# A change to a kernel

A Trainium2 kernel in raw Bass. Each change is traced through the code before it is run; then its result is given, and at the end why.

## The inputs

From the reference program:

~~~python
D_MODEL = 1024
BATCH = 1
SEQ = 128
DEPTH = 2
DEC_BATCH = 1
DEC_SEQ = 256
PAST_LEN = 128
GRID_W = 64
N_MIXERS = 2
N_A_LAYERS = (DEPTH + 1) // 2
N_B_LAYERS = DEPTH // 2
A_HEAD_DIM = 64
A_HEADS = D_MODEL // A_HEAD_DIM
A_KV_HEADS = 4
B_HEAD_DIM = 64
B_HEADS = D_MODEL // (2 * B_HEAD_DIM)
N_EXPERTS = 16
N_GROUPS = 4
EXPERTS_PER_GROUP = N_EXPERTS // N_GROUPS
TOP_K = 2
D_EXPERT = 512
N_MOD = 6
ROPE_THETA = 10000.0
Q_BLOCK = 128
EPS = 1e-6
kernel_name = 'hybrid_diffusion_gqa_diffattn_grouped_moe_step'
_drawn_inputs = setup_inputs
def setup_inputs(seed: int = 0) -> dict:
    key = jax.random.key(seed)
    ks = jax.random.split(key, 32)
    f32 = jnp.float32
    nrm = lambda k, shape, s: jax.random.normal(k, shape, f32) * s
    D = D_MODEL
    return {
        'x_prompt': nrm(ks[0], (BATCH, SEQ, D), 1.0),
        'x_sample': nrm(ks[1], (DEC_BATCH, DEC_SEQ, D), 1.0),
        'cache_k_a': nrm(ks[2], (DEC_BATCH, N_A_LAYERS, PAST_LEN, A_KV_HEADS, A_HEAD_DIM), 1.0),
        'cache_v_a': nrm(ks[3], (DEC_BATCH, N_A_LAYERS, PAST_LEN, A_KV_HEADS, A_HEAD_DIM), 1.0),
        'cache_k_b': nrm(ks[4], (DEC_BATCH, N_B_LAYERS, PAST_LEN, B_HEADS, 2, B_HEAD_DIM), 1.0),
        'cache_v_b': nrm(ks[5], (DEC_BATCH, N_B_LAYERS, PAST_LEN, B_HEADS, 2 * B_HEAD_DIM), 1.0),
        'c': nrm(ks[6], (DEC_BATCH, D), 1.0),
        'c_ctx': nrm(ks[7], (D,), 1.0),
        'w_mod': nrm(ks[8], (DEPTH, D, N_MOD * D), 0.5 * D ** -0.5),
        'b_mod': nrm(ks[9], (DEPTH, N_MOD * D), 0.02),
        'g_attn': 1.0 + nrm(ks[10], (DEPTH, D), 0.02),
        'g_ffn': 1.0 + nrm(ks[11], (DEPTH, D), 0.02),
        'w_qkv_a': nrm(ks[12], (N_A_LAYERS, D, (A_HEADS + 2 * A_KV_HEADS) * A_HEAD_DIM), D ** -0.5),
        'w_o_a': nrm(ks[13], (N_A_LAYERS, A_HEADS * A_HEAD_DIM, D), (A_HEADS * A_HEAD_DIM) ** -0.5),
        'g_q_a': 1.0 + nrm(ks[14], (N_A_LAYERS, A_HEAD_DIM), 0.02),
        'g_k_a': 1.0 + nrm(ks[15], (N_A_LAYERS, A_HEAD_DIM), 0.02),
        'w_qkv_b': nrm(ks[16], (N_B_LAYERS, D, 3 * D), D ** -0.5),
        'w_o_b': nrm(ks[17], (N_B_LAYERS, D, D), D ** -0.5),
        'lam_q1': nrm(ks[18], (N_B_LAYERS, B_HEAD_DIM), 0.1),
        'lam_k1': nrm(ks[19], (N_B_LAYERS, B_HEAD_DIM), 0.1),
        'lam_q2': nrm(ks[20], (N_B_LAYERS, B_HEAD_DIM), 0.1),
        'lam_k2': nrm(ks[21], (N_B_LAYERS, B_HEAD_DIM), 0.1),
        'g_sub_b': 1.0 + nrm(ks[22], (N_B_LAYERS, 2 * B_HEAD_DIM), 0.02),
        'w_router': nrm(ks[23], (D, N_EXPERTS), D ** -0.5),
        'b_router': nrm(ks[24], (N_EXPERTS,), 0.01),
        'w_gate': nrm(ks[25], (DEPTH, N_EXPERTS, D, D_EXPERT), D ** -0.5),
        'w_up': nrm(ks[26], (DEPTH, N_EXPERTS, D, D_EXPERT), D ** -0.5),
        'w_down': nrm(ks[27], (DEPTH, N_EXPERTS, D_EXPERT, D), D_EXPERT ** -0.5),
        'g_final': 1.0 + nrm(ks[28], (D,), 0.02),
    }
def setup_inputs(seed=0):
    import zlib
    import numpy as np
    out = dict(_drawn_inputs(seed))
    spreads = {}
    factors = {'g_attn': 2.943,
     'g_q_a': 8.0,
     'g_k_a': 3.014,
     'lam_q2': 2.893,
     'lam_k2': 2.685,
     'g_sub_b': 25.651,
     'g_final': 7.495,
     'cache_k_a': 8.0,
     'cache_v_a': 8.0,
     'cache_k_b': 8.0,
     'cache_v_b': 8.0}
    for name, (base, spread) in spreads.items():
        noise = np.random.default_rng([zlib.crc32(name.encode()), seed]).standard_normal(out[name].shape)
        drawn = base * np.exp(spread * noise) if base else spread * noise
        out[name] = __import__('jax').numpy.asarray(drawn.astype(out[name].dtype))
    for name, factor in factors.items():
        out[name] = (out[name] * factor).astype(out[name].dtype)
    return out
~~~

## The kernel

This version passes the check below. Parts that the changes do not touch are left out, as marked.

~~~python
from contextlib import ExitStack
import numpy as np
import concourse.bass as bass
from concourse import mybir
F32 = mybir.dt.float32
I32 = mybir.dt.int32
ALU = mybir.AluOpType
ACT = mybir.ActivationFunctionType
X = mybir.AxisListType.X
P = 128
D = 1024
NT = 3
KC = D // P
# ... lines 14 to 16 left out
CAP = 64
# ... lines 18 to 26 left out
C_ID, C_UP, C_ONE = 0, 128, 256
C_COS, C_SIN = 384, 512
C_REVE, C_REVG, C_THR, C_IOTA = 640, 656, 660, 665
C_TOK = C_IOTA + CAP
# ... lines 31 to 34 left out
C_QK = C_B + 2 * 2 * 8
C_SUB = C_QK + 2 * 64
C_LAM = C_SUB + P
C_WR = C_LAM
# ... lines 39 to 43 left out
C_N = C_WIDE + E
RANK_AT = [0, 1, 2] + [3 + r for r in (9, 5, 3, 6, 0, 7, 2, 8, 1, 10, 4, 11, 12)]
def chunks(w):
    d, n = w.shape[-2:]
    w = w.reshape(w.shape[:-2] + (P, d // P, n // 512, 512))
    return np.ascontiguousarray(np.moveaxis(w, -2, -4)).reshape(w.shape[:-4] + (n // 512, P, d // P * 512))
def chunks_kp(w):
    d, n = w.shape[-2:]
    w = w.reshape(w.shape[:-2] + (d // P, P, n // 512, 512))
    return np.ascontiguousarray(np.moveaxis(np.moveaxis(w, -4, -3), -2, -4)).reshape(w.shape[:-4] + (n // 512, P, d // P * 512))
def params(i):
    c = shape_constants()
    def cols(v):
        return np.moveaxis(v.reshape(v.shape[:-1] + (8, P)), -1, 0).reshape(P, -1)
# ... lines 58 to 64 stand in the diff
    c[:, C_B2:C_BEFORE] = cols(i["b_mod"].reshape(2, N_MOD, D)[:, 3:5])
    return c
def shape_constants():
    c = np.zeros((P, C_N), np.float32)
    c[:, C_ID:C_ID + P] = np.eye(P)
# ... lines 70 to 89 left out
def hybrid_step_kernel(nc, t_):
    with ExitStack() as ctx:
# ... lines 92 to 94 left out
        def S(name):
            if name not in sems:
                sems[name] = ctx.enter_context(nc.semaphore(name))
            return sems[name]
# ... lines 99 to 113 left out
        def at(name, l, n):
            if name.endswith("_more"):
                return tile_sem(name, l), n
            return S(name), n + (FIRST[name] if l == 1 else 0)
# ... lines 118 to 123 left out
        gate_ffn = sb("gate_ffn", [P, 2, D])
        cf = sb("cf", [P, C_N])
        modsb = sb("modsb", [P, 12, P])
        cs = sb("cs", [P, KC, 32])
        cvec = sb("cvec", [P, 2, KC])
        colp = sb("colp", [P, 2, 2, KC])
        a1 = sb("a1", [P, 2, KC])
        rope_qk = sb("rope_qk", [P, 2, 2, 2, 64])
        small = sb("small", [P, 16])
        ss = sb("ss", [P, 64])
        rs = sb("rs", [P, 64])
        nm = sb("nm", [P, 2, 2])
        sm = sb("sm", [P, 4, 2])
        rsm = sb("rsm", [P, 4, 2])
        work = sb("work", [P, 19520])
# ... lines 139 to 142 left out
        rkm = sb("rkm", [P, E * NT])
        rkq = sb("rkq", [P, E * NT])
        rkx = sb("rkx", [P, NT])
        PS = ctx.enter_context(nc.psum_tensor("PS", [P, 8, 512], F32))
# ... lines 147 to 153 stand in the diff
        bcol2 = cf[:, C_B2:C_BEFORE].rearrange("p (l m k) -> p l m k", l=2, m=2)
        w2 = modsb[:, 4:6, :].rearrange("p v (k e) -> p v k e", k=KC)
        shifted = modsb[:, 6:8, :].rearrange("p v (k e) -> p v k e", k=KC)
        colp2 = modsb[:, 8, 0:32].rearrange("p (v m k) -> p v m k", v=2, m=2)
        a2 = modsb[:, 8, 32:48].rearrange("p (v k) -> p v k", v=2)
        cbc = modsb[:, 8, 48:80].rearrange("p (v e) -> p v e", v=2)
        ident = cf[:, C_ID:C_ID + P]
        upper = cf[:, C_UP:C_UP + P]
        ones = cf[:, C_ONE:C_ONE + P]
        W_R1, W_R2, W_R3, W_V, W_KT, W_P, W_SQ = 0, 3072, 6144, 9216, 13312, 17408, 18944
        r1 = work[:, W_R1:W_R1 + 3072]
        r2 = work[:, W_R2:W_R2 + 3072]
        r3 = work[:, W_R3:W_R3 + 3072]
        hT = r1.rearrange("p (k n) -> p k n", k=KC)
        qT = r1.rearrange("p (k n) -> p k n", k=KC)
# ... lines 169 to 171 left out
        oT = r3.rearrange("p (k n) -> p k n", k=KC)
        v = work[:, W_V:W_V + 4096].rearrange("p (t n) -> p t n", t=4)
        kc = gate_bc[:, 0, :]
        kT = work[:, W_KT:W_KT + 4096].rearrange("p (k n) -> p k n", k=KC)
        pr_ = work[:, W_P:W_P + 1536].rearrange("p (i m n) -> p i m n", i=2, m=2)
        gate_flat = gate_bc[:].rearrange("p a b -> p (a b)")
# ... lines 178 to 184 stand in the diff
        hperm = r1.rearrange("p (t n) -> p t n", t=NT)
        gbc = work[:, W_V:W_V + 1024]
        junk = [work[:, W_R2 + 1024 * t:W_R2 + 1024 * (t + 1)] for t in range(NT)]
        hTr = work[:, W_V + 1024:W_V + 3072].rearrange("p (i b n) -> p i b n", i=2, b=2)
        sbc = work[:, W_KT:W_KT + 4096].rearrange("p (v m n) -> p v m n", v=2, m=2)
        W_E, W_S = 3072, 3072 + 3 * SLOT
        xTp = gate_flat[:, 0:1024].rearrange("p (k n) -> p k n", k=KC)
        sg = gate_flat[:, 1024:1536].rearrange("p (b n) -> p b n", b=2)
        hE = gate_flat[:, 1536:2048].rearrange("p (b n) -> p b n", b=2)
        xTx = work[:, W_S:W_S + 512].rearrange("p (k n) -> p k n", k=KC)
        hTt = work[:, W_S + 512:W_S + 1024].rearrange("p (b c n) -> p b c n", b=2, c=2)
        ys = work[:, W_S + 1024:W_S + 2560].rearrange("p (b n) -> p b n", b=3)
        hotp = work[:, W_S + 2560:W_S + 2944].rearrange("p (t n) -> p t n", t=NT)
        hot1 = modsb[:, 4:7, :]
        hotx = work[:, W_S + 2944:W_S + 3136].rearrange("p (t n) -> p t n", t=NT)
        wE = [ring[:, 0:3, :], ring[:, 3:6, :], work[:, W_E:W_S].rearrange("p (m n) -> p m n", m=3)]
        yk = [ring[:, 4 + k, 0:3072].rearrange("p (t n) -> p t n", t=NT) for k in range(2)]
        wT = [xTx.rearrange("p k n -> p (k n)")[:, 0:NT * P], modsb[:].rearrange("p a b -> p (a b)")[:, D:D + NT * P]]
        JOIN = (2, 4, 6)
        gate_join = work[:, W_S + 3136:W_S + 4160].rearrange("p (v n) -> p v n", v=2)
# ... lines 205 to 235 left out
        jobs, _ = plan()
        uses = [0] * (3 * DEEP)
        place = {}
# ... lines 239 to 252 left out
        def mod_nth(l, j):
            return {1: 2, 2: 1}.get(j, j) if l == 0 else j
# ... lines 255 to 260 left out
        def _(sp):
            freed = [None] * NSLOT
            def load(kind, l, j):
                s, _ = place[(kind, l, j)]
# ... lines 265 to 267 left out
                src = {"mod": t_["w_mod"][l], "qkv": wqkv[l], "wo": wo[l]}[kind]
                if (kind, l, j) == ("qkv", 0, 0):
                    sp.dma_start(ring[:, s, 0:2048], src[j][:, 0:2048]).then_inc(w_ready[s], 16)
                    return
                sp.dma_start(ring[:, s, :], src[j]).then_inc(w_ready[s], 16)
            def part(l, i, m, half, before, e=None):
                w = (t_["w_gate"], t_["w_up"], t_["w_down"])[m]
                src = w[l, i:i + 1] if e is None else w[l, bass.ds(e, 1)]
                sp.wait_ge(*before)
                slot = 3 * (i % DEEP) + m
                to, sem = wE[i % DEEP][:, m, 2048 * half:2048 * (half + 1)], (w_second if half else w_ready)[slot]
                sp.dma_start(to, src.rearrange("a p n -> (a p) n")[:, 2048 * half:2048 * (half + 1)]).then_inc(sem, 16)
# ... lines 280 to 307 left out
            for lo, hi in ((C_ID, C_UP), (C_G, C_QK)):
                sp.dma_start(cf[:, lo:hi], t_["params"][:, lo:hi]).then_inc(S("ld_par"), 16)
            for kind, l, j, _s in jobs:
                load(kind, l, j)
                if (kind, l, j) == ("qkv", 0, 0):
                    for lo, hi in ((C_UP, C_G), (C_QK, C_N)):
                        sp.dma_start(cf[:, lo:hi], t_["params"][:, lo:hi]).then_inc(S("ld_rest"), 16)
# ... lines 315 to 327 left out
        def _(pool):
# ... lines 329 to 334 left out
            def mod_store(l):
                pool.wait_ge(S("mod_bias"), 64)
                pool.wait_ge(*at("mod_sb", l, 12))
# ... lines 338 to 340 left out
            def row_bc(dst, l, vec, m, sem):
                pool.dma_start(dst, bc(mod_d[l, vec, m * D:(m + 1) * D])).then_inc(S(sem), 16)
# ... lines 343 to 401 left out
            pool.dma_start(y_d[(E - 2) * CAP:].rearrange("r n -> (r n)").rearrange("(p c n) -> p c n", p=P, n=512),
                           zero.unsqueeze(1).to_broadcast([P, XT + 2, 512])).then_inc(S("y_cleared"), 16)
# ... lines 404 to 416 left out
            for t in range(NT):
                pool.wait_ge(S("y_ready"), t + 1)
                dst = t_["y_prompt"] if t == 0 else t_["y_sample"][P * (t - 1):P * t, :]
                pool.dma_start(dst, yk[0][:, t, :]).then_inc(S("y_out"), 16)
            pool.wait_ge(S("y_out"), 16 * NT)
        steps = [(t, pr) for t in range(NT) for pr in range(8)]
# ... lines 423 to 430 stand in the diff
            return [0] if t == 0 else [1, 2, 3]
        def kcols(t):
            return slice(0, P) if t == 0 else slice(P, 4 * P)
        QK_BANK = (1, 3, 5, 6)
# ... lines 435 to 443 left out
            return out
        @block.tensor
        def _(pe):
            def slot_ready(kind, l, j):
# ... lines 448 to 464 stand in the diff
                    pe.wait_ge(S("cols_ready"), 1)
                for j in js:
                    tr = pe.transpose(PS[:, bank, P * j:P * (j + 1)], modsb[:, j, :], ident)
                tr.then_inc(S("cols_turned"), 1)
            def norm_transposes(l, t):
                pe.wait_ge(*at("xn_ready", l, t + 1))
                for half in range(2):
                    g = 2 * t + half
                    for c in range(4):
                        tr = pe.transpose(PS[:, g, P * c:P * (c + 1)], xn[:, t, P * (4 * half + c):P * (4 * half + c + 1)], ident)
                    tr.then_inc(S("xn_turned"), 1)
            def first_projection():
                s = slot_ready("qkv", 0, 0)
                for half in range(2):
                    if half:
                        pe.wait_ge(w_second[s], 16)
                    for t in range(NT):
                        pe.wait_ge(*at("hT_act" if half else "hT_dve", 0, t + 1))
                        for k in range(4 * half, 4 * half + 4):
                            if t == 2 and k == 2:
                                turn_cols(0, 6, (1, 3))
                            mm = pe.matmul(PS[:, 2 * t, :], hT[:, k, P * t:P * (t + 1)], ring[:, s, 512 * k:512 * (k + 1)],
                                           start=(k == 0), stop=(k == KC - 1))
                        if half:
                            mm.then_inc(S("qkv_done"), 1)
# ... lines 490 to 495 left out
            def add_rows(l, t):
                pe.wait_ge(*at("r_ready", l, t + 1))
                for g in range(2):
                    mm = pe.matmul(PS[:, JOIN[t] + g, :], ident, yk[0][:, t, 512 * g:512 * (g + 1)], start=False, stop=t > 0)
                if t:
                    mm.then_inc(S("joined"), 1)
            def project(l, kind, nslots, lhs, ready, within=None, first=0):
                for j in range(first, nslots):
                    s = slot_ready(kind, l, j)
                    for t in range(NT):
# ... lines 506 to 510 left out
                        for k in range(KC):
                            if within:
                                within(j, t, k)
                            mm = pe.matmul(PS[:, 2 * t, :], lhs[:, k, P * t:P * (t + 1)], ring[:, s, 512 * k:512 * (k + 1)],
                                           start=(k == 0), stop=(k == KC - 1))
                        mm.then_inc(S(f"{kind}_done"), 1)
# ... lines 517 to 530 left out
            def qk_transposes(l):
# ... lines 532 to 534 left out
                for n, (what, b, a, cnt) in enumerate(qk_groups(l)):
# ... lines 536 to 543 left out
                    for c in range(cnt):
                        i = a + c
                        if what == "k":
                            src = kc[:, P * i:P * (i + 1)] if b == 3 else k_[:, b, P * i:P * (i + 1)]
                        else:
                            src = q[:, b, P * i:P * (i + 1)]
                        tr = pe.transpose(PS[:, QK_BANK[n % 4], P * c:P * (c + 1)], src, ident)
                    tr.then_inc(S("qk_turned"), 1)
            def scores(l, i):
                t, pr = steps[i]
                nk = P * len(blocks_of(t))
# ... lines 555 to 561 left out
                for m in range(2):
                    mm = pe.matmul(PS[:, 2 * (i % 2) + m, 0:nk], qT[64 * m:64 * m + 64, pr, P * t:P * (t + 1)],
                                   kT[64 * m:64 * m + 64, pr // 4 if l == 0 else pr, kcols(t)], start=True, stop=True)
                mm.then_inc(S("s_done"), 1)
            def turn_p(l, i):
                t, pr = steps[i]
# ... lines 568 to 573 left out
                for m in range(2 if l == 0 else 1):
                    for c in range(len(blocks_of(t))):
                        tr = pe.transpose(PS[:, pT_bank(l, i, m), P * c:P * (c + 1)], pr_[:, i % 2, m, P * c:P * (c + 1)], ident)
                tr.then_inc(S("p_turned"), 1)
            def times_v(l, i):
                t, pr = steps[i]
# ... lines 580 to 583 left out
                if i or l:
                    pe.wait_ge(*at("o_copied", l, i))
                for m in range(2 if l == 0 else 1):
                    for c, b in enumerate(bl):
                        if l == 0:
                            g = 2 * (pr // 4) + m
                            out, vals = PS[:, 6, 64 * m:64 * m + 64], v[:, b, 64 * g:64 * g + 64]
                        else:
                            out, vals = PS[:, 6, 0:P], v[:, b, P * pr:P * (pr + 1)]
                        mm = pe.matmul(out, ptt[:, i % 2, m, P * c:P * (c + 1)], vals, start=(c == 0), stop=(c == len(bl) - 1))
# ... lines 594 to 606 stand in the diff
                for g in (2 * t, 2 * t + 1):
# ... lines 608 to 614 stand in the diff
                    for u in ((0, 1), (), (2,))[t]:
                        o_transposes(l, u)
                    pe.wait_ge(*at("oT_dve", l, t + 1))
                    pe.wait_ge(*at("oT_act", l, t + 1))
                return f
            def turn_ffn(l):
                pe.wait_ge(*at("mod_sb", l, 12))
                for i in range(4):
                    tr = pe.transpose(PS[:, 7, P * i:P * (i + 1)], modsb[:, 6 + i, :], ident)
                tr.then_inc(S("cols_turned"), 1)
            def sum_shifts(l):
                pe.wait_ge(S("cols_ready"), 3 * l + 3)
                pe.matmul(PS[:, 7, 0:256], ones, shifted.rearrange("p v k e -> p (v k e)"),
                          start=True, stop=True).then_inc(S("cols_turned"), 1)
            def x_turn(l, t, sides):
                B = (1, 3) if t % 2 == 0 else (5, 7)
                for half in sides:
                    pe.wait_ge(*at("x_attn", l, NT * half + t + 1))
                    if t == 1 and half:
                        pe.wait_ge(S("cols_ready"), 3 * l + 4)
                    if t == 2:
                        pe.wait_ge(*at("hr_dve" if half else "hr_act", l, 1))
                    for c in range(4):
                        tr = pe.transpose(PS[:, B[half], P * c:P * (c + 1)],
                                          x[:, t, P * (4 * half + c):P * (4 * half + c + 1)], ident)
                    tr.then_inc(S("hr_turned"), 1)
            def logits(l, t, sides=(0, 1)):
                if t == 0:
                    pe.wait_ge(S("cols_ready"), 3 * l + 3)
                for half in sides:
                    pe.wait_ge(*at("hr_dve" if half else "hr_act", l, t + 1))
                    for k in range(4 * half, 4 * half + 4):
                        mm = pe.matmul(PS[:, 6, E * t:E * (t + 1)], hTr[:, t % 2, half, P * (k % 4):P * (k % 4 + 1)],
                                       w2[:, min(t, 1), k, :], start=(k == 0), stop=(k == KC - 1))
                    if half:
                        mm.then_inc(S("logits"), 1)
# ... lines 651 to 664 left out
            def ranks(l):
# ... lines 666 to 669 left out
                for t in range(NT):
                    mm = pe.matmul(PS[:, 4, 0:16], ones, R(16 * t, 16), start=(t == 0), stop=(t == NT - 1))
                mm.then_inc(S("ranks"), 1)
            def experts(l):
# ... lines 674 to 677 left out
                def pick_first():
                    pe.wait_ge(*at("one_hot_main", l, 1))
                    pe.wait_ge(*at("h_ready", l, NT))
                    for k in range(KC):
                        for t in range(NT):
                            mm = pe.matmul(PS[:, 0 if k < 4 else 6, P * (k % 4):P * (k % 4 + 1)], hperm[:, t, P * k:P * (k + 1)],
                                           hotp[:, t, :], start=(t == 0), stop=(t == NT - 1))
                        if k % 4 == 3:
                            mm.then_inc(S("pick_one"), 1)
                def index_pair(pair):
# ... lines 688 to 691 left out
                    for t in range(NT):
                        mm = pe.matmul(PS[:, 6, 0:1], hot[:, t, :], cf[:, C_TOK + t:C_TOK + t + 1],
                                       start=(t == 0), stop=(t == NT - 1))
                    mm.then_inc(S("idx_main"), 1)
                def turn_pair(pair):
                    pe.wait_ge(*at("idx_ready", l, pair))
                    pe.wait_ge(*at("x_rows", l, 16 * pair))
                    for k in range(KC):
                        tr = pe.transpose(PS[:, 0 if k < 4 else 6, P * (k % 4):P * (k % 4 + 1)], xrow[:, P * k:P * (k + 1)], ident)
                    tr.then_inc(S("x_picked_main"), 1)
                def pick_further(e, nth):
                    pe.wait_ge(*at("one_hot_more", l, nth + e))
                    for t in range(NT):
                        for g in range(2):
                            mm = pe.matmul(PS[CAP * g:CAP * (g + 1), 4, :], hotx[:, t, :], hperm[:, t, 512 * g:512 * (g + 1)],
                                           start=(t == 0), stop=(t == NT - 1))
                    mm.then_inc(tile_sem("x_picked_more", l), 1)
                def turn_further(nth):
                    pe.wait_ge(*at("x_row_more", l, nth))
                    for c in range(4):
                        tr = pe.transpose(PS[:, 4, P * c:P * (c + 1)], xro[:, P * c:P * (c + 1)], ident)
                    tr.then_inc(tile_sem("x_turned_more", l), 1)
# ... lines 714 to 719 left out
                def gate_up(b, e, nth, between=None):
# ... lines 721 to 725 left out
                    for k in range(KC):
# ... lines 727 to 738 left out
                        if k == 3 and not b:
                            mm.then_inc(S("gu_half"), 1)
                    mm.then_inc(tile_sem(f"gu_{tag(b)}", l), 1)
                def turn_w():
# ... lines 743 to 748 left out
                    mm.then_inc(S("w_turned"), 1)
                def join(i):
                    pe.wait_ge(*at("wT_ready", l, 1))
                    for t in range(NT):
# ... lines 753 to 758 left out
                        if i == 1 and t == 0:
                            mm.then_inc(S("joined"), 1)
# ... lines 761 to 865 left out
        def _(dve):
            chain = [0]
            def link(ins):
                chain[0] += 1
                ins.then_inc(S("dve_chain"), 1)
                dve.wait_ge(S("dve_chain"), chain[0])
            def done(ins, sem, n):
                sem = S(sem) if isinstance(sem, str) else sem
                ins.then_inc(sem, 1)
                dve.wait_ge(sem, n)
            roots = [0]
            def rstd(n, inv_n, o=0):
                roots[0] += 1
                dve.tensor_scalar(rs[:, o:o + n], ss[:, o:o + n], inv_n, EPS, ALU.mult, ALU.add).then_inc(S("var_ready"), 1)
# ... lines 880 to 883 left out
            def norm_attn(l, t):
# ... lines 885 to 887 left out
                dve.tensor_scalar(xn[:, t, :], src, rs[:, t:t + 1], None, ALU.mult).then_inc(S("xn_ready"), 1)
            def cols(l, bank, js):
# ... lines 890 to 895 left out
                for vec in range(2):
                    ins = dve.tensor_tensor(colp[:, vec, :, :].rearrange("p m (j g) -> p m j g", j=2)[:, :, j0:j1, :],
# ... lines 898 to 901 left out
                for vec in range(2):
                    ins = dve.scalar_tensor_tensor(a1[:, vec, ks], colp[:, vec, 1, ks], 1.0, gcol[:, l, ks], ALU.add, ALU.mult)
# ... lines 904 to 911 left out
            def rope_tables():
                link(dve.tensor_scalar(gqk[:, 0, :], gqk[:, 0, :], 0.125, None, ALU.mult))
                for w in range(2):
                    for t in range(2):
# ... lines 916 to 919 left out
                        o4 = rope_qk[:, w, 1, t, :].rearrange("p (r f d) -> p r f d", r=2, f=2)
                        for f in range(2):
                            ins = dve.tensor_tensor(o4[:, :, f, :], s4[:, :, f, :], g4[:, :, 1 - f, :], ALU.mult)
# ... lines 923 to 925 left out
            def rope(dst, nh, cos, sin, end=link):
# ... lines 927 to 931 left out
                for rc in range(2):
                    for f in range(2):
                        sn = sin[:, 32 * rc + 16 * f:32 * rc + 16 * f + 16]
                        ins = dve.tensor_tensor(t5[:, rc::2, f, :], s5[:, rc::2, 1 - f, :],
# ... lines 936 to 963 left out
            def evac_group(l, n, what, b, a, cnt, copy):
                src = PS[:, QK_BANK[n % 4], 0:P * cnt].rearrange("p (c n) -> p c n", c=cnt)
                dst = (kT if what == "k" else qT)[:, a:a + cnt, P * b:P * (b + 1)]
                return copy(dst, src)
# ... lines 968 to 972 left out
            def row_max(l, i):
                t, pr = steps[i]
                nk = P * len(blocks_of(t))
                dve.wait_ge(*at("s_done", l, i + 1))
                dve.tensor_reduce(nm[:, i % 2, :], PS[:, 2 * (i % 2):2 * (i % 2) + 2, 0:nk], X, ALU.max,
                                  negate=True).then_inc(S("nm_ready"), 1)
            def after_exp(l, i):
                t, pr = steps[i]
                nk = P * len(blocks_of(t))
                r = rsm[:, i % 4, :]
                dve.wait_ge(*at("p_ready", l, i + 1))
                if l == 0:
                    if i >= 4:
                        dve.wait_ge(S("o_copied"), i - 3)
# ... lines 987 to 994 stand in the diff
                t, pr = steps[i]
                nk = P * len(blocks_of(t))
                dve.wait_ge(*at("p_turned", 0, i + 1))
                if i >= 2:
                    dve.wait_ge(*at("o_done", 0, i - 1))
                dve.tensor_copy(ptt[:, i % 2, 0, 0:nk], PS[:, 4, 0:nk]).then_inc(S("pT_dve"), 1)
            def take_o(l, i):
                t, pr = steps[i]
                dve.wait_ge(*at("o_done", l, i + 1))
                if l == 0:
                    dst = q[:, t, :].rearrange("p (m f d) -> p m f d", m=2, f=2)[:, pr // 4, :, 64 * (pr % 4):64 * (pr % 4) + 64]
                    src = PS[:, 6, 0:P].rearrange("p (f d) -> p f d", f=2)
                    dve.wait_ge(S("rsm_ready"), i + 1)
# ... lines 1008 to 1028 stand in the diff
                    if i < n:
                        row_max(l, i)
                    if l == 0 and 2 <= i < n + 2:
                        take_pT(i - 2)
                    if 1 <= i <= n:
# ... lines 1034 to 1051 stand in the diff
                    dve.wait_ge(S("x_kept"), NT)
                for j in range(2):
                    if j == 1:
                        ffn_cols(l)
                        dve.wait_ge(*at("ld_rows", l, 80))
                        for vec in range(2):
                            ins = dve.scalar_tensor_tensor(sbc[:, vec, 1, :], sbc[:, vec, 1, :], 1.0, gbc, ALU.add, ALU.mult)
                        link(ins)
                    for t in range(NT):
                        n = NT * j + t
                        dve.wait_ge(*at("wo_done", l, n + 1))
                        done(dve.tensor_tensor(tmp2[:, 0:512], PS[:, 2 * t, :], gate_bc[:, min(t, 1), 512 * j:512 * (j + 1)],
                                               ALU.mult), *at("wo_copied", l, n + 1))
                        done(dve.tensor_tensor(x[:, t, 512 * j:512 * (j + 1)], x[:, t, 512 * j:512 * (j + 1)], tmp2[:, 0:512],
# ... lines 1066 to 1070 left out
            def ffn_cols(l):
# ... lines 1072 to 1074 left out
                for vec in range(2):
                    ins = dve.tensor_tensor(colp2[:, vec, :, :].rearrange("p m (j g) -> p m j g", j=2),
# ... lines 1077 to 1079 left out
                for vec in range(2):
                    ins = dve.scalar_tensor_tensor(a2[:, vec, :], colp2[:, vec, 1, :], 1.0, gcol2[:, l, :], ALU.add, ALU.mult)
                link(ins)
                for vec in range(2):
                    for dst, by in ((w2, a2[:, vec, :]), (shifted, colp2[:, vec, 0, :])):
                        ins = dve.tensor_tensor(dst[:, vec], wr, by.unsqueeze(2).to_broadcast([P, KC, E]), ALU.mult)
# ... lines 1086 to 1114 left out
            def route(l):
# ... lines 1116 to 1127 left out
                for t in range(NT):
                    ins = dve.scalar_tensor_tensor(sg_[:, E * t:E * (t + 1)], PS[:, 6, E * t:E * (t + 1)], rs[:, t:t + 1],
# ... lines 1130 to 1159 left out
                for k, o in enumerate((oh1, oh2)):
                    ins = dve.scalar_tensor_tensor(t3(o, 12), place4, float(k), inside, ALU.is_equal, ALU.mult)
# ... lines 1162 to 1242 left out
            def experts(l):
# ... lines 1244 to 1290 left out
                def next_further(e):
# ... lines 1292 to 1295 left out
                    one_hot(hotx.unsqueeze(1), rkx[:].unsqueeze(1)).then_inc(tile_sem("one_hot_more", l), 1)
# ... lines 1297 to 1340 left out
                for e in range(2, E):
# ... lines 1342 to 1344 left out
                    if e == 4:
# ... lines 1346 to 1348 left out
                        for vec in range(2):
                            for g in range(2):
                                side = slice(CAP * g, CAP * (g + 1))
# ... lines 1352 to 1394 left out
            dve.tensor_scalar(gsub, gsub, 1.0 - lam0, None, ALU.mult).then_inc(S("lam_dots"), 1)
            dve.wait_ge(S("lam_exp"), 1)
            link(dve.tensor_tensor(small[:, 4:5], small[:, 3:4], small[:, 2:3], ALU.subtract))
            link(dve.tensor_scalar(small[:, 4:5], small[:, 4:5], -lam0, None, ALU.add))
# ... lines 1399 to 1402 left out
            oT_even(0, range(NT))
# ... lines 1404 to 1412 left out
            weighted(0, 2)
            hT_even(1, 1)
            norm_attn(1, 2)
            hT_even(1, 2)
# ... lines 1417 to 1426 stand in the diff
            experts(1)
            weighted(1, 0)
            keep_gated(1, 1)
            weighted(1, 1)
# ... lines 1431 to 1434 left out
        def _(act):
            def square(tag, dst, t, src=None):
                act.activation(dst, x[:, t, :] if src is None else src, ACT.Square,
                               accum_out=ss[:, t:t + 1]).then_inc(S(f"sq_{tag}"), 1)
# ... lines 1439 to 1441 left out
            def scale_y(l, t):
                act.wait_ge(*at(f"ld_y{t}", l, 32))
                act.activation(yk[0][:, t, :], yk[0][:, t, :], ACT.Identity, scale=small[:, 8 + t:9 + t]).then_inc(S("y_scaled"), 1)
            roots = [0]
            def root(n, o=0):
                roots[0] += 1
                act.wait_ge(S("var_ready"), roots[0])
                act.activation(rs[:, o:o + n], rs[:, o:o + n], ACT.Sqrt).then_inc(S("std_ready"), 1)
            def take_mod(l, j):
                if l == 1 and j in (0, 4):
                    act.wait_ge(S("cols_turned") if j == 0 else S("mod_stored"), 2 if j == 0 else 32)
                act.wait_ge(*at("mod_ps", l, mod_nth(l, j) + 1))
                act.copy(modsb[:, j, :], PS[:, 7, 0:P]).then_inc(S("mod_sb"), 1)
            def hT_odd(l, ts):
                act.wait_ge(S("a1_ready"), l + 2)
                for t in ts:
# ... lines 1458 to 1460 left out
                    for c in range(4):
                        ins = act.activation(hT[:, 4 + c, P * t:P * (t + 1)], PS[:, g, P * c:P * (c + 1)], ACT.Identity,
                                             scale=a1[:, vec, 4 + c:5 + c], bias=colp[:, vec, 0, 4 + c:5 + c])
                    ins.then_inc(S("hT_act"), 1)
            def take_qkv(l, js):
                for j in js:
                    for t in range(NT):
                        act.wait_ge(*at("qkv_done", l, NT * j + t + 1))
                        src = PS[:, 2 * t, :]
# ... lines 1470 to 1482 left out
            def square_heads(name, src, nh, o, copied):
                act.wait_ge(S("qkv_copied"), copied)
                for t in range(NT):
                    n = nh * 64
                    act.activation(sqb[:, o + n * t:o + n * (t + 1)], src[:, t, 0:n], ACT.Square).then_inc(S(name), 1)
            def qk_odd(l):
                for n, (what, b, a, cnt) in enumerate(qk_groups(l)):
                    if n % 2 == 1:
                        act.wait_ge(*at("qk_turned", l, n + 1))
                        src = PS[:, QK_BANK[n % 4], 0:P * cnt].rearrange("p (c n) -> p c n", c=cnt)
                        act.copy((kT if what == "k" else qT)[:, a:a + cnt, P * b:P * (b + 1)], src).then_inc(S("qkT_act"), 1)
            def exps(l, i):
                t, pr = steps[i]
                nk = P * len(blocks_of(t))
# ... lines 1497 to 1501 left out
                for m in range(2):
                    ins = act.activation(pr_[:, i % 2, m, 0:nk], PS[:, 2 * (i % 2) + m, 0:nk], ACT.Exp,
                                         bias=nm[:, i % 2, m:m + 1], accum_out=sm[:, i % 4, m:m + 1])
                ins.then_inc(S("p_ready"), 1)
            def take_pT(l, i):
                t, pr = steps[i]
                nk = P * len(blocks_of(t))
                m = 1 if l == 0 else 0
                act.wait_ge(*at("p_turned", l, i + 1))
# ... lines 1511 to 1550 stand in the diff
                    act.wait_ge(*at("logits", l, 1))
                act.copy(hTr[:, t % 2, 0, :], PS[:, 1 if t % 2 == 0 else 5, :]).then_inc(S("hr_act"), 1)
            def route(l):
                for t in range(NT):
                    if t == 2:
                        turned_x(l, t)
                    act.wait_ge(*at("x_attn", l, NT + t + 1))
                    act.activation(junk[t], x[:, t, :], ACT.Square, accum_out=ss[:, t:t + 1]).then_inc(S("sq_ffn"), 1)
# ... lines 1559 to 1563 left out
            def experts(l):
                for half in range(2):
                    act.wait_ge(*at("pick_one", l, half + 1))
                    act.copy(xTp[:, 4 * half:4 * half + 4, :],
                             PS[:, 6 if half else 0, :].rearrange("p (k n) -> p k n", k=4)).then_inc(S("xT_one"), 1)
# ... lines 1569 to 1574 left out
                act.copy(ss[0:1, 20:21], cf[0:1, 0:1]).then_inc(S("y_main"), 1)
                act.copy(ss[0:1, 21:22], cf[0:1, 0:1]).then_inc(tile_sem("y_more", l), 1)
                act.copy(ss[0:1, 22:23], cf[0:1, 0:1]).then_inc(tile_sem("y_stored_more", l), HALVES)
# ... lines 1578 to 1583 left out
                def take_y(b, buf, nth, c, sem):
                    act.wait_ge(*at(f"down_{tag(b)}", l, nth))
                    act.activation(ys[:, buf, :], PS[:, 4 * b + 3, :], ACT.Copy).then_inc(tile_sem(f"y_{tag(b)}", l), 1)
# ... lines 1587 to 1624 left out
                act.copy(ss[0:1, 23:24], cf[0:1, 0:1]).then_inc(S("more_stored"), 1)
# ... lines 1626 to 1631 left out
            act.activation(cs[:, :, 0:2], cvec[:].rearrange("p v k -> p k v"), ACT.Silu).then_inc(S("cs_ready"), 1)
# ... lines 1633 to 1635 left out
            for j in (0, 2, 1, 3):
                take_mod(0, j)
            hT_odd(0, range(NT))
            act.wait_ge(S("lam_dots"), 1)
            act.activation(small[:, 2:4], small[:, 0:2], ACT.Exp).then_inc(S("lam_exp"), 1)
            for l in range(2):
                if l == 0:
# ... lines 1643 to 1646 left out
                    square_heads("k_squared", k_, 4, 3072, 9)
                    root(12)
                    for slot in MOD_BEFORE:
                        take_mod(*slot)
                else:
# ... lines 1652 to 1661 stand in the diff
                    for t in range(NT):
                        act.wait_ge(*at("joined", 0, t + 1))
                        square("attn", k_[:, t, :], t, summed(t))
                        if t == 1:
                            scale_y(0, 2)
                        act.wait_ge(*at("xn_ready", 1, t + 1))
                        act.copy(x[:, t, :], summed(t)).then_inc(S("x_kept"), 1)
# ... lines 1669 to 1673 left out
_INS = ['x_prompt', 'x_sample', 'cache_k_a', 'cache_v_a', 'cache_k_b', 'cache_v_b', 'c', 'c_ctx', 'w_mod', 'b_mod',
        'g_attn', 'g_ffn', 'w_qkv_a', 'w_o_a', 'g_q_a', 'g_k_a', 'w_qkv_b', 'w_o_b', 'lam_q1', 'lam_k1', 'lam_q2',
        'lam_k2', 'g_sub_b', 'w_router', 'b_router', 'w_gate', 'w_up', 'w_down', 'g_final']
_OUTS = [("y_prompt", (128, 1024)), ("y_sample", (256, 1024)), ("state_k0", (128, 256)), ("state_v0", (128, 256)),
         ("state_k1", (128, 1024)), ("state_v1", (128, 1024))]
def kernel(**inputs):
    import concourse.bacc as _bacc
    from concourse.bass_utils import run_bass_kernel_spmd as _run
# ... lines 1682 to 1689 stand in the diff
    laid["cond"] = np.ascontiguousarray(np.concatenate([given["c_ctx"].reshape(P, KC), given["c"][0].reshape(P, KC)], 1))
    laid["params"] = params(given)
    laid["lam"] = np.tile(np.concatenate([given[f"lam_{n}"][0] for n in ("q1", "k1", "q2", "k2")]), (P, 1))
    gone = ("c", "c_ctx", "g_attn", "g_q_a", "g_k_a", "g_sub_b", "lam_q1", "lam_k1", "lam_q2", "lam_k2", "w_router", "b_router")
    for name, a in [(n, laid.get(n, given[n])) for n in _INS if n not in gone] + [(n, laid[n]) for n in ("cond", "params", "lam")]:
# ... lines 1695 to 1700 left out
    y_p, y_s, k_a, v_a, k_b, v_b = (r.results[0][f"out_{n}_dram"] for n, _ in _OUTS)
    return (y_p.reshape(1, 128, 1024), y_s.reshape(1, 256, 1024), k_a.reshape(1, 1, 128, 4, 64),
            v_a.reshape(1, 1, 128, 4, 64), k_b.reshape(1, 1, 128, 8, 2, 64), v_b.reshape(1, 1, 128, 8, 128))
~~~

## The check

Each version is built for the chip and then run in the instruction-level simulator with its race detector on. The run must end, and the outputs must be finite and agree with the reference within bounds. A version can fail by a data race, a semaphore race, a deadlock, NaN or inf, wrong values, a read of memory that it has not written, or a refusal by the build. The simulator fills memory that was never written with NaN and refuses most reads of bytes that still belong to an earlier tile.

## Change 1, to the kernel above

~~~diff
--- before.py
+++ after.py
@@ -58,7 +58,7 @@
     c[:, C_G:C_B] = cols(i["g_attn"])
     c[:, C_B:C_QK] = cols(i["b_mod"].reshape(2, N_MOD, D)[:, 0:2])
     c[:, C_QK:C_SUB] = np.concatenate([i["g_q_a"][0], i["g_k_a"][0]])
-    c[:, C_SUB:C_LAM] = i["g_sub_b"][0]
+    c[:, C_SUB:C_LAM] = i["g_sub_b"][0][:, None]
     c[:, C_WR:C_BR] = np.moveaxis(i["w_router"].reshape(8, P, E), 0, 1).reshape(P, 8 * E)
     c[:, C_BR:C_G2] = i["b_router"]
     c[:, C_G2:C_B2] = cols(i["g_ffn"])
@@ -147,7 +147,7 @@
         gcol = cf[:, C_G:C_B].rearrange("p (l k) -> p l k", l=2)
         bcol = cf[:, C_B:C_QK].rearrange("p (l m k) -> p l m k", l=2, m=2)
         gqk = cf[:, C_QK:C_SUB].rearrange("p (w d) -> p w d", w=2)
-        gsub = cf[:, C_SUB:C_LAM]
+        gsub = cf[:, C_SUB:C_SUB + 1]
         wr = cf[:, C_WR:C_BR].rearrange("p (k e) -> p k e", k=KC)
         br = cf[:, C_BR:C_G2]
         gcol2 = cf[:, C_G2:C_B2].rearrange("p (l k) -> p l k", l=2)
@@ -178,7 +178,6 @@
         ptt = gate_flat[:, 0:1536].rearrange("p (i m n) -> p i m n", i=2, m=2)
         zero = gate_flat[:, 1536:2048]
         lamv = gate_bc[:, 1, 0:256].rearrange("p (a b) -> p a b", a=4)
-        sqo = work[:, W_SQ:W_SQ + 2 * P].rearrange("p (a b) -> p a b", a=2)
         sqb = work[:, W_KT:W_KT + 4096]
         tmp1 = work[:, W_P:W_P + 1024]
         tmp2 = work[:, W_P + 1024:W_P + 2048]
@@ -423,8 +422,13 @@
         MOD_BEFORE = [(0, 4), (0, 5), (0, 6)]
         MOD_WITHIN = ({i: slot for i, slot in zip(range(0, 26, 3), [(0, j) for j in range(7, 12)] + [(1, j) for j in range(4)])},
                       {i: (1, j) for i, j in zip(range(1, 24, 3), range(4, 12))})
-        SUB_AT = 19
-        SUB_HEADS = {20: (0, 3), 21: (3, 6), 22: (6, 8), 23: (8, 10), 24: (10, 12), 25: (12, 14), 26: (14, 16)}
+        SUB_AT = 20
+        SUB_HALVES = {21: 0, 22: 1, 23: 2, 24: 3}
+        def half_heads(n):
+            t, h = n // 2, n % 2
+            return t, slice(512 * h, 512 * (h + 1)), slice(4 * n, 4 * n + 4)
+        def squares(n):
+            return gate_ffn[:, n // 2 % 2, 512 * (n % 2):512 * (n % 2 + 1)]
         def pT_bank(l, i, m):
             return 4 + m if l == 0 else 4 + i % 2
         def blocks_of(t):
@@ -448,17 +452,20 @@
                 s, u = place[(kind, l, j)]
                 pe.wait_ge(w_ready[s], 16 * (u + 1))
                 return s
-            def mod_slot(l, j):
-                s = slot_ready("mod", l, j)
-                if l == 0 and j == 0:
-                    pe.wait_ge(S("cs_ready"), 1)
-                if j or l:
-                    pe.wait_ge(*at("mod_sb", l, mod_nth(l, j)))
-                for k in range(KC):
+            def mod_slot(l, j, parts=range(4)):
+                s, _ = place[("mod", l, j)]
+                if 0 in parts:
+                    slot_ready("mod", l, j)
+                    if l == 0 and j == 0:
+                        pe.wait_ge(S("cs_ready"), 1)
+                    if j or l:
+                        pe.wait_ge(*at("mod_sb", l, mod_nth(l, j)))
+                for k in (2 * part + i for part in parts for i in range(2)):
                     for g in range(4):
                         mm = pe.matmul(PS[32 * g:32 * g + 32, 7, 0:P], cs[:, k, :],
                                        ring[:, s, 512 * k + P * g:512 * k + P * (g + 1)], start=(k == 0), stop=(k == KC - 1))
-                mm.then_inc(S("mod_ps"), 1)
+                if 3 in parts:
+                    mm.then_inc(S("mod_ps"), 1)
             def turn_cols(l, bank, js=range(4)):
                 pe.wait_ge(*at("mod_sb", l, mod_nth(l, js[-1]) + 1))
                 if l == 0 and 1 in js:
@@ -594,13 +601,17 @@
                 mm.then_inc(S("o_done"), 1)
             def attention(l):
                 n = len(steps)
+                def mod_part(i, side):
+                    for at_step, part in ((i, side), (i - 1, 2 + side)):
+                        if at_step in MOD_WITHIN[l]:
+                            mod_slot(*MOD_WITHIN[l][at_step], (part,))
                 for i in range(n + 3):
                     if i < n:
                         scores(l, i)
+                    mod_part(i, 0)
                     if 2 <= i < n + 2:
                         turn_p(l, i - 2)
-                    if i in MOD_WITHIN[l]:
-                        mod_slot(*MOD_WITHIN[l][i])
+                    mod_part(i, 1)
                     if i >= 3:
                         times_v(l, i - 3)
             def o_transposes(l, t):
@@ -608,7 +619,8 @@
                     half = g % 2
                     pe.wait_ge(*(at("o_copied", 0, 8 * (t + 1)) if l == 0 else (S("o_ready"), t + 1)))
                     for c in range(4):
-                        tr = pe.transpose(PS[:, g, P * c:P * (c + 1)], q[:, t, 4 * half + c::KC], ident)
+                        a = 4 * half + c
+                        tr = pe.transpose(PS[:, g, P * c:P * (c + 1)], q[:, t, P * a:P * (a + 1)] if l else q[:, t, a::KC], ident)
                     tr.then_inc(S("o_turned"), 1)
             def oT_ready(l):
                 def f(t):
@@ -987,8 +999,7 @@
                     dve.reciprocal(r, sm[:, i % 4, :]).then_inc(S("rsm_ready"), 1)
                     return
                 link(dve.reciprocal(r, sm[:, i % 4, :]))
-                dve.tensor_tensor(r[:, 1:2], r[:, 1:2], small[:, 4:5], ALU.mult)
-                link(dve.tensor_scalar(pr_[:, i % 2, 0, 0:nk], pr_[:, i % 2, 0, 0:nk], r[:, 0:1], None, ALU.mult))
+                link(dve.tensor_scalar(r[:, 1:2], r[:, 1:2], small[:, 4:5], sm[:, i % 4, 0:1], ALU.mult, ALU.mult))
                 dve.scalar_tensor_tensor(pr_[:, i % 2, 0, 0:nk], pr_[:, i % 2, 1, 0:nk], r[:, 1:2],
                                          pr_[:, i % 2, 0, 0:nk], ALU.mult, ALU.add).then_inc(S("a_ready"), 1)
             def take_pT(i):
@@ -1008,21 +1019,24 @@
                     dve.tensor_tensor(dst, src, rsm[:, i % 4, :].unsqueeze(2).to_broadcast([P, 2, 64]),
                                       ALU.mult).then_inc(S("o_copied"), 1)
                 else:
-                    dve.tensor_copy(q[:, t, P * pr:P * (pr + 1)], PS[:, 6, 0:P]).then_inc(S("o_copied"), 1)
+                    dve.tensor_scalar(q[:, t, P * pr:P * (pr + 1)], PS[:, 6, 0:P], rsm[:, i % 4, 0:1], None,
+                                      ALU.mult).then_inc(S("o_copied"), 1)
+            def sub_sum(n):
+                dve.wait_ge(S("o_squared"), n + 1)
+                done(dve.tensor_reduce(ss[:, half_heads(n)[2]], squares(n).rearrange("p (h d) -> p h d", h=4), X, ALU.add),
+                     "o_summed", n + 1)
             def sub_var(o, n):
-                dve.wait_ge(S("o_squared"), o + n)
                 roots[0] += 1
                 dve.tensor_scalar(rs[:, o:o + n], ss[:, o:o + n], 1.0 / P, EPS, ALU.mult, ALU.add).then_inc(S("var_ready"), 1)
             def sub_rstd(o, n):
                 dve.wait_ge(S("std_ready"), roots[0])
                 link(dve.reciprocal(rs[:, o:o + n], rs[:, o:o + n]))
-            def sub_scale(lo, hi):
-                for n in range(lo, hi):
-                    t, h = n // 8, n % 8
-                    ins = dve.scalar_tensor_tensor(q[:, t, P * h:P * (h + 1)], q[:, t, P * h:P * (h + 1)],
-                                                   rs[:, n:n + 1], gsub, ALU.mult, ALU.mult)
-                    if h == 7:
-                        done(ins, "o_ready", t + 1)
+            def sub_scale(n):
+                t, half, heads = half_heads(n)
+                o4 = q[:, t, half].rearrange("p (h d) -> p h d", h=4)
+                ins = dve.tensor_tensor(o4, o4, rs[:, heads].unsqueeze(2).to_broadcast([P, 4, P]), ALU.mult)
+                if n % 2:
+                    done(ins, "o_ready", t + 1)
             def attention(l):
                 n = len(steps)
                 for i in range(n + 3):
@@ -1034,18 +1048,23 @@
                         after_exp(l, i - 1)
                     if i >= 3:
                         take_o(l, i - 3)
+                    if l == 1 and i >= 8 and i % 4 == 0:
+                        sub_sum(i // 4 - 2)
                     if l == 1 and i == SUB_AT:
                         sub_var(0, 16)
                     if l == 1 and i == SUB_AT + 1:
                         sub_rstd(0, 16)
-                    if l == 1 and i in SUB_HEADS:
-                        sub_scale(*SUB_HEADS[i])
+                    if l == 1 and i in SUB_HALVES:
+                        sub_scale(SUB_HALVES[i])
             def oT_even(l, ts):
                 dve.wait_ge(*at("state_out", l, 32))
                 for g in (2 * t for t in ts):
                     dve.wait_ge(*at("o_turned", l, g + 1))
-                    dve.tensor_copy(oT[:, 0:4, P * (g // 2):P * (g // 2 + 1)],
-                                    PS[:, g, :].rearrange("p (c n) -> p c n", c=4)).then_inc(S("oT_dve"), 1)
+                    dst, src = oT[:, 0:4, P * (g // 2):P * (g // 2 + 1)], PS[:, g, :].rearrange("p (c n) -> p c n", c=4)
+                    if l:
+                        dve.tensor_scalar(dst, src, gsub, None, ALU.mult).then_inc(S("oT_dve"), 1)
+                    else:
+                        dve.tensor_copy(dst, src).then_inc(S("oT_dve"), 1)
             def attn_to_ffn(l):
                 dve.wait_ge(*at("ld_gate_attn", l, 32))
                 if l == 1:
@@ -1417,10 +1436,13 @@
             qk_norm_rope(1)
             qk_even(1)
             attention(1)
-            oT_even(1, (0, 1))
+            sub_sum(5)
             sub_var(16, 8)
+            oT_even(1, (0,))
             sub_rstd(16, 8)
-            sub_scale(16, 24)
+            oT_even(1, (1,))
+            sub_scale(4)
+            sub_scale(5)
             oT_even(1, (2,))
             attn_to_ffn(1)
             route(1)
@@ -1511,40 +1533,36 @@
                 if i >= 2:
                     act.wait_ge(*at("o_done", l, i - 1))
                 act.copy(ptt[:, i % 2, m, 0:nk], PS[:, pT_bank(l, i, m), 0:nk]).then_inc(S("pT_act"), 1)
-            def square_o(i):
-                t, pr = steps[i]
-                act.wait_ge(*at("o_copied", 1, i + 1))
-                if i >= 2:
-                    act.wait_ge(S("o_squared"), i - 1)
-                act.activation(sqo[:, i % 2, :], q[:, t, P * pr:P * (pr + 1)], ACT.Square,
-                               accum_out=ss[:, 8 * t + pr:8 * t + pr + 1]).then_inc(S("o_squared"), 1)
+            def square_o(n):
+                t, half, heads = half_heads(n)
+                act.wait_ge(*at("o_copied", 1, heads.stop))
+                if n >= 4:
+                    act.wait_ge(S("o_summed"), n - 3)
+                act.activation(squares(n), q[:, t, half], ACT.Square).then_inc(S("o_squared"), 1)
             def attention(l):
                 n = len(steps)
-                squared = 0
                 for i in range(n + 3):
                     if 2 <= i < n + 2:
                         take_pT(l, i - 2)
                     if i < n:
                         exps(l, i)
-                    if i in MOD_WITHIN[l]:
-                        take_mod(*MOD_WITHIN[l][i])
+                    if i - 1 in MOD_WITHIN[l]:
+                        take_mod(*MOD_WITHIN[l][i - 1])
+                    if l == 1 and i >= 7 and i % 4 == 3:
+                        square_o(i // 4 - 1)
                     if l == 1 and i == SUB_AT:
-                        while squared < 16:
-                            square_o(squared)
-                            squared += 1
                         root(16)
-                    elif l == 1 and i >= 4 and squared < i - 3:
-                        square_o(squared)
-                        squared += 1
                 if l == 1:
-                    for i in range(squared, n):
-                        square_o(i)
+                    square_o(5)
             def oT_odd(l, ts):
                 act.wait_ge(*at("state_out", l, 32))
                 for g in (2 * t + 1 for t in ts):
                     act.wait_ge(*at("o_turned", l, g + 1))
-                    act.copy(oT[:, 4:8, P * (g // 2):P * (g // 2 + 1)],
-                             PS[:, g, :].rearrange("p (c n) -> p c n", c=4)).then_inc(S("oT_act"), 1)
+                    dst, src = oT[:, 4:8, P * (g // 2):P * (g // 2 + 1)], PS[:, g, :].rearrange("p (c n) -> p c n", c=4)
+                    if l:
+                        act.activation(dst, src, ACT.Copy, scale=gsub).then_inc(S("oT_act"), 1)
+                    else:
+                        act.copy(dst, src).then_inc(S("oT_act"), 1)
             def turned_x(l, t):
                 act.wait_ge(*at("hr_turned", l, 2 * t + 1))
                 if t == 2:
@@ -1652,10 +1670,10 @@
                     take_qkv(1, range(6))
                 qk_odd(l)
                 attention(l)
-                oT_odd(l, (0, 1))
+                oT_odd(l, (0,))
                 if l == 1:
                     root(8, 16)
-                oT_odd(l, (2,))
+                oT_odd(l, (1, 2))
                 route(l)
                 experts(l)
                 if l == 0:
@@ -1682,8 +1700,8 @@
     nc = _bacc.Bacc("TRN2", target_bir_lowering=False, num_devices=1, dynamic_dma_scratch_size=8192)
     arrays, tensors = {}, {}
     given = {n: np.ascontiguousarray(inputs[n]) for n in _INS}
-    laid = {n: chunks(given[n]) for n in ("w_mod", "w_o_a", "w_o_b")}
-    laid |= {n: chunks_kp(given[n]) for n in ("w_qkv_a", "w_qkv_b")}
+    laid = {n: chunks(given[n]) for n in ("w_mod", "w_o_a")}
+    laid |= {n: chunks_kp(given[n]) for n in ("w_qkv_a", "w_qkv_b", "w_o_b")}
     for n in ("w_gate", "w_up", "w_down"):
         w = given[n]
         laid[n] = np.ascontiguousarray(np.moveaxis(w.reshape(w.shape[:2] + (-1, P, w.shape[-1])), 2, 3)).reshape(w.shape[:2] + (P, SLOT))
~~~

### Trace

1. Hunks, in order:
   - `params`: `g_sub_b` is laid down partitions, not along columns.
   - `gsub` becomes `cf[:, C_SUB:C_SUB + 1]`. `sqo` is dropped.
   - `SUB_AT` goes from 19 to 20. `SUB_HALVES`, `half_heads` and `squares` (in `gate_ffn`) are new.
   - `mod_slot` is split into four parts of two k (bank 7). PE `attention` spreads them over two steps.
   - `o_transposes` reads contiguous blocks for l=1.
   - `after_exp` (l=1) defers the 1/s0 factor. `take_o` applies it.
   - `sub_sum` is new, on semaphore `o_summed`. `sub_scale` works by halves. `oT_even` and `oT_odd` multiply by `gsub` for l=1.
   - DVE and ACT tails are reordered. ACT `square_o` covers four heads, and `take_mod` comes one step later.
   - `w_o_b` moves to `chunks_kp`.

2. Layout. For l=1 the transpose now takes `q[:, t, P*a:P*(a+1)]` with a = 4·half+c, so oT[p, a, n] is feature 128a+p. `chunks_kp` reshapes rows as (d//P, P), putting row 128k+p at partition p, block k. These agree. Layer 0 keeps `a::KC` (feature 8p+a) and `w_o_a` keeps `chunks`, row 8p+k. In layer 1 block a is head a, so partition p is dimension p of the head, and `gsub[p]` is `g_sub_b[p]`. `[:, None]` broadcasts [128,1] over 128 columns, so column `C_SUB` holds it. The multiply by `1.0 - lam0` covers that column.

3. Is `gsub` ready for ACT? Its writer increments `lam_dots`, and ACT runs `act.wait_ge(S("lam_dots"), 1)` before its layer loop. DVE later waits `lam_exp`, which ACT raises after that wait. `act.activation(dst, src, ACT.Copy, scale=gsub)` has a [P,1] fp32 scale in SBUF and a PSUM source. The Trainium skill allows per-partition pointer scales on an ACTIVATE. The DVE `tensor_scalar` has one PSUM input and an SBUF scalar, which is legal.

4. Softmax algebra. r = (1/s0, 1/s1), and r1 becomes (1/s1)(−lam)(s0), with two fp32 scalars of one dtype. P = p0 + p1·r1, and `take_o` multiplies by 1/s0, giving p0/s0 − lam·p1/s1. The second `link` orders r1 before its use. s0/s1 is bounded by about 384 either way, so overflow is not expected.

5. Is `rsm[:, i % 4]` overwritten before `take_o` reads it? Step j's reciprocal runs in DVE iteration j+1 and `take_o(j-4)` in iteration j−1. Layer 0 has an explicit `o_copied` wait and layer 1 has none. In iteration j, `after_exp(j-1)` issues two `link` instructions after `take_o(j-4)` and waits on each. DVE is strict FIFO by the Trainium skill, so the older read has finished. Ordered. For `sm`, the new scalar read precedes `a_ready` of its step. `turn_p` must follow that before `pr_[i % 2]` can be refilled two steps later, and `sm` has four slots. The printed lines show the shape of that chain, though the waits at the head of `exps` are left out.

6. Mod parts. Keys for l=1 are 1, 4, …, 22; for l=0, 0, 3, …, 24. At key 1, i=1 runs parts 0 and 1 (k 0..3), and i=2 runs parts 2 and 3 (k 4..7), with `mod_ps` on part 3. Key 24 ends at i=25, below 27. `start` falls only on k=0 in each quadrant of bank 7. The matmuls between go to banks 0–3, 4/5 and 6, so no bits are cleared in bank 7. Part 0 holds the `mod_sb` wait, and later parts follow it on PE. ACT takes at i = key+1, up to 25, and the next slot starts at key+3. No cycle appears.

7. Squares. `square_o(n)` at ACT i=4n+7: n=0 at 7, n=3 at 19, n=4 at 23, n=5 after the loop. It waits `o_copied` 4n+4, from `take_o(4n+3)` in DVE iteration 4n+6. `sub_sum(n)` runs in iteration 4n+8: 8, 12, 16, 20, 24, with n=5 after. It waits `o_squared` n+1. n=4 reuses n=0's half after `o_summed` ≥ 1, and n=5 reuses n=1's after 2. `half_heads` gives `ss` columns 4n..4n+3, equal to 8t+pr.

8. Deadlock at 20? DVE iteration 20 runs `sub_sum(3)` after ACT's step 19 square, then `sub_var(0, 16)`. ACT's root at 20 waits on that. DVE 20 needs ACT work only through steps 19 and below plus PE `times_v(17)`, which uses `take_pT(17)` of ACT step 19. Closed. `sub_rstd` follows at 21, and `o_ready` becomes 1 at 22 and 2 at 24.

9. Tail. PE `f(0)` transposes t=0 and 1 (`o_ready` 1, 2) before waiting on oT. DVE: `sub_sum(5)`, `sub_var`, even t=0, `sub_rstd`, even t=1, scale 4 and 5, even t=2. ACT: square 5, odd t=0, root, odd t=1 and 2. ACT's root waits on `sub_var`, already issued; `sub_rstd` waits on ACT only past t=0. PE reaches t=2 at `o_ready` 3, after DVE's halves, and t=1's transposes were issued in `f(0)`. Layer 0's ACT order stays 0, 1, 2.

10. `sub_scale` writes q after `sub_sum`'s wait on the squares that read it. The even half has no `done`, but the odd half follows on the FIFO and `done` waits. The broadcast `rs` operand is SBUF fp32.

11. Is `gate_ffn` free? It holds the FFN gate rows. Layer 0's consumers come before attention 1 in DVE order, and squares 0 follows `o_copied` of layer 1. Layer 1's rows need `mod_store(1)`, which waits twelve `mod_sb`; the twelfth comes at ACT i=23. Squares 4 and 5 and their sums run at or after that point, so an early reload would collide with them. The reload's waits lie in the left-out Pool lines. The printed lines give no unordered pair, so this remains open.

12. Forecast. Layout, algebra, counts and waits close throughout. The riskiest new access is the squares in `gate_ffn` against its layer 1 reload. Its reuse among squares is closed by `act.wait_ge(S("o_summed"), n - 3)`, while the reload's order rests on unseen lines. A pass is expected, with a data race there as the main alternative.

Verdict before the run: it passes the check (chance of passing: 71 in 100).

### Result

The version failed with a data race.

~~~text
PsumBankConflict: PSUM bank conflict (core 0): PE WRITE(PS) and the earlier Activation READ(PS) both use PSUM bank 7, partitions 0-31, and nothing orders them: the earlier instruction is Activation instruction #133 and engine PE is only synchronized with Activation instructions through #132.
Prior Instruction I-11183 : ACT TensorCopy wait:S[mod_ps]>=16 out=[dt.float32@modsb_set+384:[[1536, 128], [1, 128]]] in=[dt.float32@PS_set+3584:[[4096, 128], [1, 128]]]  update:S[mod_sb]++1
Current Instruction I-2804 :  PE Matmult wait:S[mod_sb]>=12 out=[dt.float32@PS_set+3584:[[4096, 128], [1, 128]]] in=[dt.float32@cf_set:[[1292, 128], [1, 128]], dt.float32@modsb_set+768:[[1536, 128], [1, 128]]] start_tensor_calc=True stop_tensor_calc=True is_transpose=True tile_size=(128, 128) tile_position=(0, 0) 
~~~

## Trying a fix

The Activation copy waits `mod_ps` 16 and writes `modsb` at 384, so it is `take_mod(1, 3)` reading bank 7. The PE write waits `mod_sb` 12 and reads `modsb` at 768: the first transpose of `turn_ffn(0)`. Twelve counts cover layer 0's columns only. Slot (1, 3) has key 24. Before the change ACT took it in iteration 24, ahead of `take_pT(0, 23)` in iteration 25, whose `pT_act` likely gates `times_v(0, 23)`, so PE was ordered by way of it. The line `if i - 1 in MOD_WITHIN[l]:` moves the copy to iteration 25, behind that last `take_pT`. A repair can order `turn_ffn(0)` after the sixteenth `mod_sb`. Waiting there keeps the later take and the split parts. Layer 1 already waits for all twelve of its takes.

~~~diff
--- before.py
+++ after.py
@@ -631,5 +631,5 @@
                 return f
             def turn_ffn(l):
-                pe.wait_ge(*at("mod_sb", l, 12))
+                pe.wait_ge(*at("mod_sb", l, 12 if l else 16))
                 for i in range(4):
                     tr = pe.transpose(PS[:, 7, P * i:P * (i + 1)], modsb[:, 6 + i, :], ident)
~~~

Layer 0 adds twelve `mod_sb` counts and slots (1, 0) to (1, 3) add four, so 16 is raised by the very copy in the message. PE has already issued the last part of slot (1, 3), so ACT needs nothing later from PE and no deadlock follows. Later `mod_sb` counts come from the same engine in order. The remaining risk is a hidden second race, chiefly layer 1's `gate_ffn` reload against the squares, whose waits are not printed. Chance of passing: 77 in 100.

The patched version passed the check.

The run confirms that waiting for `mod_sb` 16 orders `turn_ffn(0)` after the last bank 7 copy, and no second race appeared at `gate_ffn`; the patched version was not run on a chip. The patch cures the fault and keeps the later take and the split parts. It gives up only the overlap of that copy with the transposes. That `pT_act` gated `times_v(0, 23)` was a guess at left-out lines. The call of `turn_ffn(0)`, on whose place after slot (1, 3) the argument against a deadlock rests, is left out too.

## Why change 1 failed

The Trainium skill's PSUM page gives the rule: a TensorE write and a ScalarE access to one bank and quadrant at once collide, whichever columns they touch. The wait of `turn_ffn` counted the columns that it reads, not the reads of the bank that it writes. Before the change, the last mod copy stood ahead of the last `take_pT`, and an order on that later copy would have covered it. The message fits this: PE is ordered through Activation instruction #132, which by the printed loop is the last `take_pT`, and the mod copy is #133. The PE wait that gives this order is not printed. A chip could be harmed too: wrong reads, or slot (1, 3) overwritten before it is copied (not run).

The trace in hindsight. Step 6 went wrong. It noted "ACT takes at i = key+1, up to 25" and asked only whether a cycle arises or whether `start` clears bits. It never asked who writes bank 7 after the last slot.

`turn_ffn`, printed unchanged, does. ACT's copies by then number 4, plus 3 from `MOD_BEFORE`, plus 9 from `MOD_WITHIN[0]`, which is 16, while its wait asked for 12. The printed loop of ACT `attention` puts `take_pT` ahead of `take_mod`, so the diff and the loop show that the last mod copy falls behind the last `take_pT`. Which ACT copy PE had waited for before `turn_ffn(0)` stands in left-out lines.

Step 12's claim that "counts and waits close throughout" was false for the same reason. It named a data race only as an alternative, at `gate_ffn`. The collision that step 11 left open has the same lines in the patched version, which passed the check.

Of the trace's other counts, those of steps 7 and 8 hold: sixteen heads squared before i = 20, and `o_ready` 1 at 22 and 2 at 24.

To carry over. When a change delays a PSUM evacuation by a step, list every later access to that bank and quadrant by another engine, and check that its waits, direct or by way of other waits, cover each evacuation that comes before it, not just those that fill the columns it reads. The old order may have come only from a wait on an unrelated later copy on the evacuating engine.
